# A change to a kernel

A Trainium2 kernel in Tile. Each change is traced through the code before it is run; then its result is given, and at the end why.

## The inputs

From the reference program:

~~~python
D_MODEL = 1024
BATCH = 1
SEQ = 256
DEPTH = 1
MLA_HEADS = 8
MLA_Q_RANK = 384
MLA_KV_RANK = 256
MLA_NOPE = 64
MLA_ROPE = 32
MLA_V = 64
ROPE_BASE = 10000.0
DIFF_HEADS = 4
DIFF_D = 64
IN_SPLITS = (MLA_Q_RANK, MLA_KV_RANK, MLA_ROPE,
             2 * DIFF_HEADS * DIFF_D, 2 * DIFF_HEADS * DIFF_D, DIFF_HEADS * 2 * DIFF_D)
IN_WIDTH = sum(IN_SPLITS)
IN_OFFSETS = tuple(int(v) for v in np.cumsum(IN_SPLITS)[:-1])
REL_BUCKETS = 32
REL_MAX_DIST = 128
MEM_LEN = 256
MEM_HEADS = 4
MEM_HEAD_DIM = D_MODEL // MEM_HEADS
D_FF = 2816
Q_BLOCK = 128
ALPHA = (2.0 * DEPTH) ** 0.25
BETA = (8.0 * DEPTH) ** -0.25
LN_EPS = 1e-5
RMS_EPS = 1e-6
DEPTH_2 = 2
HEAD_DIM = 64
N_HEADS = D_MODEL // HEAD_DIM
HEADS_A = (N_HEADS * 3) // 8
HEADS_B = N_HEADS // 4
HEADS_C = N_HEADS - HEADS_A - HEADS_B
D_A = HEADS_A * HEAD_DIM
D_B = HEADS_B * HEAD_DIM
D_C = HEADS_C * HEAD_DIM
D_MIX = D_A + D_B + D_C
D_PROJ = 2 * D_A + 2 * D_B + 3 * D_C
CONV_A_WIDTH = 31
CONV_C_WIDTH = 3
def setup_inputs(seed=0):
    out = dict(first_inputs(seed))
    for name, value in second_inputs(seed + 1).items():
        if name != "x":
            out[name + "_2"] = value
    for name, value in third_inputs(seed + 2).items():
        if name != "x":
            out[name + "_3"] = value
    return out
def setup_inputs(seed=0):
    import zlib
    import numpy as np
    out = dict(_drawn_inputs(seed))
    spreads = {}
    factors = {'q_norm_g': 8.0,
     'kv_norm_g': 8.0,
     'lam_q1': 3.017,
     'lam_k1': 4.56,
     'lam_q2': 2.973,
     'lam_k2': 4.108,
     'diff_norm_g': 3.338,
     'b_gate': 4.084,
     'norm1_g_3': 8.0,
     'q_norm_g_3': 8.0,
     'k_norm_g_3': 8.0,
     'conv_b_3': 8.0,
     'd_skip_3': 200.0,
     'ssd_norm_g_3': 8.0,
     'norm2_g_3': 8.0,
     'w_peer_q_3': 3.755,
     'peer_keys1_3': 3.769,
     'peer_keys2_3': 3.819,
     'peer_u_3': 4.098,
     'peer_v_3': 3.735}
    for name, (base, spread) in spreads.items():
        noise = np.random.default_rng([zlib.crc32(name.encode()), seed]).standard_normal(out[name].shape)
        drawn = base * np.exp(spread * noise) if base else spread * noise
        out[name] = __import__('jax').numpy.asarray(drawn.astype(out[name].dtype))
    for name, factor in factors.items():
        out[name] = (out[name] * factor).astype(out[name].dtype)
    return out
~~~

## The kernel

This version passes the check below. Parts that the changes do not touch are left out, as marked.

~~~python
import math
from contextlib import ExitStack
import numpy as np
import concourse.bass as bass
from concourse import mybir
F32 = mybir.dt.float32
F32R = mybir.dt.float32r
BF16 = mybir.dt.bfloat16
U32 = mybir.dt.uint32
AF = mybir.ActivationFunctionType
OP = mybir.AluOpType
AX = mybir.AxisListType
# ... lines 13 to 23 left out
        self.K, self.k, self.at = K, k, 0.0
    def __call__(self, us):
        self.at = max(self.at, self.K.now - 3000) + us * self.k
# ... lines 27 to 38 left out
    def __init__(self, hi, lo, ready=False):
# ... lines 40 to 47 left out
    def at(self, k, s=slice(None)):
        return self.p[0][:, k, s], self.p[1][:, k, s]
class LayerNorm:
    def __init__(self, K, xs, i, a, eps, T=True):
        self.K, self.xs, self.i, self.a, self.eps, self.T = K, xs, i, a, eps, T
        self.ys, self.xT = [], None
    def load(self):
        K = self.K
        self.g = K.bcast(2 * self.i, 1024, "lg", K.big, bufs=1)
        self.b = K.bcast(2 * self.i + 1, 1024, "lb", K.big, bufs=1)
    def fin(self, t, acc):
# ... lines 59 to 63 left out
        for n in range(2):
            c = slice(n * 512, n * 512 + 512)
            nc.vector.scalar_tensor_tensor(r[:, c], self.xs[t][:, c], self.a, acc[n], op0=OP.mult, op1=OP.add)
            nc.vector.bn_stats(st[:, n], r[:, c])
        mv, rs = K.ln_rs(st, 2, self.eps)
        y = K.t([128, 1024], f"x{t}", K.xp)
        for n in range(2):
            c = slice(n * 512, n * 512 + 512)
            nc.vector.scalar_tensor_tensor(y[:, c], r[:, c], mv[:, 0:1], self.g[:, c], op0=OP.subtract, op1=OP.mult)
        for n in range(2):
            c = slice(n * 512, n * 512 + 512)
            nc.vector.scalar_tensor_tensor(y[:, c], y[:, c], rs[:, :1], self.b[:, c], op0=OP.mult, op1=OP.add)
        self.ys.append(y)
        if self.T:
            K.spawn(K.tchain(y, t, self.xT), L_LN)
class Gated:
    def __init__(self, K, ya):
        self.K, self.ya, self.xT = K, ya, None
# ... lines 82 to 99 left out
class RmsNorm:
    def __init__(self, K, xs, row, half=False, final=None, last=False, spill=None):
        self.K, self.xs, self.row, self.half, self.final, self.last, self.spill = K, xs, row, half, final, last, spill
    def load(self):
        K = self.K
# ... lines 105 to 107 left out
    def fin(self, t, acc):
# ... lines 109 to 111 left out
        for n in range(2):
            c = slice(n * 512, n * 512 + 512)
            if self.half:
                K.nc.vector.scalar_tensor_tensor(x[:, c], acc[n], 0.5, x[:, c], op0=OP.mult, op1=OP.add)
            else:
                K.nc.vector.tensor_tensor(x[:, c], acc[n], x[:, c], op=OP.add)
        lat = L_RMS
        if self.final is not None:
            lat += L_RMS
            rs = K.rms_rs(x)
            for n in range(2):
                c = slice(n * 512, n * 512 + 512)
                K.nc.vector.scalar_tensor_tensor(x[:, c], x[:, c], rs, self.gf[:, c], op0=OP.mult, op1=OP.mult)
# ... lines 125 to 127 left out
class Kern:
    def __init__(self, tc, A):
        self.tc, self.nc, self.A = tc, tc.nc, A
        self.now, self.tasks = 0.0, []
        self.made, self.coming = {}, []
# ... lines 133 to 152 left out
    def spawn(self, gen, wait=None):
        self.tasks.append([self.cond(wait), gen])
# ... lines 155 to 185 left out
    def pool(self, ctx, name, bufs, **kw):
        return ctx.enter_context(self.tc.tile_pool(name=name, bufs=bufs, **kw))
    def open_base(self, ctx):
        self.const = self.pool(ctx, "const", 1)
        self.sm = self.pool(ctx, "sm", 2)
        self.xt0 = self.pool(ctx, "xt0", 1)
        self.flip = 0
        self.ps = self.pool(ctx, "ps", 8, space=PSUM)
        nc = self.nc
        self.ident = self.const.tile([128, 128], F32, name="ident")
        nc.gpsimd.memset(self.ident, 0.0)
        nc.gpsimd.affine_select(out=self.ident, in_=self.ident, compare_op=OP.not_equal, fill=1.0, base=0,
                                pattern=[[-1, 128]], channel_multiplier=1)
# ... lines 199 to 205 stand in the diff
        self.base = self.wh, self.wl
        self.rings = [self.base]
    def more_weights(self, ctx, n, share=False):
        w = self.pool(ctx, "w2h", n), self.pool(ctx, "w2l", n)
        if share:
            self.rings = [self.base, w]
            ctx.callback(setattr, self, "rings", [self.base])
        return w
# ... lines 214 to 217 left out
    def W(self, src, kg, cb, pool=None, eng=None):
        nc = self.nc
        key = src.tensor.name, src.offset
        if key in self.made:
            return self.made.pop(key)
        n = kg * cb
        if pool is None:
            pool = self.rings[0]
            self.rings = self.rings[1:] + [pool]
        wh, wl = pool
        eng = eng or self.one
        raw = self.wr.tile([128, 2048], F32, name="wraw", tag="wraw")
        nc.sync.dma_start(raw[:, :n], src)
        kk = max(1, 1024 // cb)
        parts = []
        for i, k0 in enumerate(range(0, kg, kk)):
            m = min(kk, kg - k0) * cb
            h = wh.tile([128, 1024], F32R, name="whi", tag="whi")
            l = wl.tile([128, 1024], F32R, name="wlo", tag="wlo")
            r = raw[:, k0 * cb:k0 * cb + m]
            nc.scalar.activation(h[:, :m], r, AF.Copy)
            eng[i % len(eng)].tensor_tensor(l[:, :m], r, h[:, :m].bitcast(F32), op=OP.subtract)
            parts.append((h, l))
        def get(k, c0=0, c1=cb):
            h, l = parts[k // kk]
            o = (k % kk) * cb
            return h[:, o + c0:o + c1], l[:, o + c0:o + c1]
        return get
    def ahead(self):
        for src, kg, cb in self.coming:
            self.made[src.tensor.name, src.offset] = self.W(src, kg, cb, self.base)
        self.coming = []
# ... lines 250 to 253 left out
    def hl(self, src, hi, lo, eng=None):
        self.nc.scalar.activation(hi, src, AF.Copy)
        (eng or self.nc.vector).tensor_tensor(lo, src, hi.bitcast(F32), op=OP.subtract)
    def fm256(self, xT, w, kt=8, ncol=2):
        p = self.bank([128, 2, 256])
        for b in range(ncol):
            for k in range(kt):
                self.mm3(p[:, b], w(k, b * 128, b * 128 + 128), xT.at(k), k == 0, k == kt - 1)
            yield
        return p
    def tm_w(self, name, nb, kt=8, kg=4, cb=512, lead=(), pool=None):
        return [self.W(self.A[name][lead + (g, nb)], kg, cb, pool) for g in range(kt // kg)]
    def tm_t(self, xT, ws, t, kt=8, cb=512):
        p = self.bank([128, 512])
        kg = kt // len(ws)
        for k in range(kt):
            self.mm3(p[:, :cb], xT.at(k, ts(t)), ws[k // kg](k % kg), k == 0, k == kt - 1)
        return p
# ... lines 272 to 277 left out
    def rstd(self, ms, n, scale, eps, tag="rs"):
        v = self.t([128, 32], tag + "e")
        r = self.t([128, 32], tag)
        self.nc.gpsimd.tensor_scalar(v[:, :n], ms, scale, eps, op0=OP.mult, op1=OP.add)
        self.nc.gpsimd.tensor_tensor(r[:, :n], v[:, :n], self.nhalf[:, :n], op=OP.pow)
        return r
    def ln_rs(self, st, nb, eps):
        mv = self.t([128, 2], "mv")
        self.nc.vector.bn_aggr(mv, st[:, :nb])
        return mv, self.rstd(mv[:, 1:2], 1, 1.0, eps)
# ... lines 288 to 291 left out
    def new_xT(self, last=False):
        self.flip = 0 if last else 1 - self.flip
        xt = self.xt1 if self.flip else self.xt0
        return XT(xt.tile([128, 8, 256], F32R, name="xh", tag="xh"),
                  xt.tile([128, 8, 256], F32R, name="xl", tag="xl"))
    def to_T(self, h, n, t, xT, k0=0):
# ... lines 298 to 310 left out
    def rms_rs(self, x):
# ... lines 312 to 319 left out
        nc.gpsimd.tensor_scalar(v, ms[:, 0:1], ms[:, 1:2], 1e-6, op0=OP.add, op1=OP.add)
        nc.gpsimd.tensor_tensor(r, v, self.nhalf[:, :1], op=OP.pow)
        return r
    def rms_to_T(self, x, t, g, xT, lat):
        rs = self.rms_rs(x)
        h = self.t([128, 1024], "hn", self.big)
        for j in range(2):
            c = slice(j * 512, j * 512 + 512)
            self.nc.vector.scalar_tensor_tensor(h[:, c], x[:, c], rs, g[:, c], op0=OP.mult, op1=OP.mult)
        self.spawn(self.tchain(h, t, xT), lat)
# ... lines 330 to 336 stand in the diff
        NF, TM, TAIL = 11, 2, 3
        acc = [[None, None], [None, None]]
        def weights(f, pool=None, eng=None):
            return [self.W(A[n][lead + (0, f)], 8, 256, pool, eng) for n in (n1, n3)]
# ... lines 341 to 353 left out
        pools = self.base, self.w2
        ws = [weights(0, pools[0])]
        for t in range(2):
            yield xT.ev[t]
            for f in range(TM):
                if f == len(ws):
                    ws.append(weights(f, pools[f], self.two))
                p = self.bank([128, 2, 256])
                for i, w in enumerate(ws[f]):
# ... lines 363 to 365 left out
                self.spawn(turn(glu(p), t, hs[f]), L_GLU)
# ... lines 367 to 381 left out
        def down(fs):
            ws = {f: self.W(A[n2][lead + (f, 0)], 2, 1024, self.w2) for f in fs}
# ... lines 384 to 390 left out
            for t in range(2):
                for part in (fs[:-1], fs[-1:]) if last and t == 0 else (fs,):
                    for n in range(2):
                        for f in part:
                            yield hs[f].ev[t]
                            for b in range(2):
                                self.mm3(acc[t][n], hs[f].at(b, ts(t)), ws[f](b, n * 512, n * 512 + 512),
# ... lines 398 to 403 left out
        for f in range(TM, NF):
            hs.append((yield from up(f)))
# ... lines 406 to 410 left out
    def softmax(self, S, nh, nk, scale):
# ... lines 412 to 416 left out
        for h in range(nh):
            nc.scalar.activation(S[:, h, :nk], S[:, h, :nk], AF.Exp, bias=nm[:, h:h + 1], scale=scale,
# ... lines 419 to 421 left out
    def scores4(self, t, nk, pool, mm, evac, halves=False):
# ... lines 423 to 428 left out
        for sl in sets:
            hs = range(4)[sl]
            banks.append(self.bank([128, len(hs), nk]))
# ... lines 432 to 447 left out
    def block1(self):
        nc, A = self.nc, self.A
        xT = self.new_xT()
# ... lines 451 to 456 left out
            yield
        self.spawn(late(), 20000)
        n = LayerNorm(self, xs, 0, 2.0 * ALPHA, 4e-5)
# ... lines 460 to 482 stand in the diff
        raw = self.wr.tile([128, 2048], F32, name="wraw", tag="wraw")
        self.nc.sync.dma_start(raw, src)
        r = raw.rearrange("p (k c) -> p k c", k=8)
# ... lines 486 to 490 left out
    def mixer1(self, xT, prep):
        nc, A = self.nc, self.A
        mm = nc.tensor.matmul
        with ExitStack() as ctx:
# ... lines 495 to 501 stand in the diff
            gd = self.bcast(9, 128, "gd", m1)
            nc.vector.tensor_scalar(gd, gd, 0.8, None, op0=OP.mult)
            bg = m1.tile([128, 16], F32, name="bg")
# ... lines 505 to 520 left out
                self.to_T(cn, 5, t, cT)
                self.done(cT.ev[t], L_HL)
            ws = []
            for t in range(2):
# ... lines 525 to 531 stand in the diff
                        self.mm3(p, xT.at(k, ts(t)), ws[j][k // 3](k % 3), k == 0, k == 7)
# ... lines 533 to 540 stand in the diff
                dst = (qd if c < 2 else kd)[:, 2 * (c % 2):2 * (c % 2) + 2]
                nc.scalar.activation(dst, p, AF.Copy)
            vd = [m1.tile([128, 512], F32, name=f"vd{t}") for t in range(2)]
            ws = self.tm_w("w_in_v", 0)
            for t in range(2):
                p = self.tm_t(xT, ws, t)
                nc.scalar.activation(vd[t], p, AF.Copy)
                yield
            qT = m1.tile([96, 8, 256], F32, name="qT")
            kT = m1.tile([96, 8, 256], F32, name="kT")
            vm = [m1.tile([128, 8, 64], F32, name=f"vm{t}") for t in range(2)]
            qt = [self.t([128, 8, 96], f"qt{t}", a1) for t in range(2)]
            kt = [self.t([128, 8, 96], f"kt{t}", a1) for t in range(2)]
# ... lines 554 to 571 left out
            for t in range(2):
                kr = ca[t][:, None, 640:672]
                a, b = rope(kr, t, 1)
                nc.vector.tensor_tensor(kt[t][:, :, 64:], a.to_broadcast([128, 8, 32]), b.to_broadcast([128, 8, 32]),
                                        op=OP.add)
            yield cT.ev
            for j in range(2):
                w = self.W(A["w_q_b"][0, j], 3, 384)
                for t in range(2):
# ... lines 581 to 586 left out
                    if j == 1:
                        a, b = rope(qt[t][:, :, 64:], t, 8)
                        nc.vector.tensor_tensor(qt[t][:, :, 64:], a, b, op=OP.add)
                        self.spawn(turn(qt[t], qT, t), 3000)
            for j in range(2):
                w = self.W(A["w_kv_b"][0, j], 2, 512)
                for t in range(2):
# ... lines 594 to 597 left out
                    nc.scalar.activation(kt[t][:, 4 * j:4 * j + 4, :64], p[:, :, :64], AF.Copy)
                    nc.scalar.activation(vm[t][:, 4 * j:4 * j + 4], p[:, :, 64:], AF.Copy)
                    yield
                    if j == 1:
                        self.spawn(turn(kt[t], kT, t), 1500)
            yield lambda: left.n == 4
            pA.close()
            b1 = self.pool(ctx, "b1", 1)
            self.sp = self.pool(ctx, "sp", 3)
            mask = b1.tile([128, 256], F32, name="mask")
# ... lines 608 to 614 stand in the diff
            nlam = prep["nlam"]
            S3, pv1 = Sem(3), Sem(1)
            oT = XT(b1.tile([128, 4, 256], F32R, name="oTh"), b1.tile([128, 4, 256], F32R, name="oTl"))
            sc = 96 ** -0.5
            def latent_attn(g):
                P = []
                for t in range(2):
# ... lines 622 to 625 left out
                    def evac(S, p, sl, hs):
                        nc.vector.scalar_tensor_tensor(S[:, sl, :nk], p, sc,
                                                       mk[:, None, :].to_broadcast([128, len(hs), nk]),
                                                       op0=OP.mult, op1=OP.add)
# ... lines 630 to 634 left out
                    P.append(S)
# ... lines 636 to 641 left out
            odT = XT(b1.tile([128, 4, 256], F32R, name="odTh"), b1.tile([128, 4, 256], F32R, name="odTl"))
            ods = {}
            def diff_attn(t, g):
                nk = 128 * (t + 1)
                def score(p, h):
                    b = slice(64 * (h % 2), 64 * (h % 2) + 64)
                    j = 2 * g + h // 2
                    self.mm(p, qd[b, j, ts(t)], kd[b, j, :nk], True, True)
                def evac(S, p, sl, hs):
                    nc.vector.scalar_tensor_tensor(S[:, sl, :nk], p, 0.125,
                                                   bias[:, 4 * g:4 * g + 4, 256 - nk:][:, sl], op0=OP.mult, op1=OP.add)
# ... lines 653 to 655 left out
                for i in range(2):
# ... lines 657 to 659 left out
                    nc.vector.scalar_tensor_tensor(S[:, 2 * i, :nk], S[:, 2 * i, :nk], rc[:, 2 * i:2 * i + 1],
                                                   S[:, 2 * i + 1, :nk], op0=OP.mult, op1=OP.add)
# ... lines 662 to 666 left out
                for i in range(2):
# ... lines 668 to 672 left out
                    qs.append(q)
# ... lines 674 to 682 left out
                o = self.t([128, 4, 128], "od", b1)
# ... lines 684 to 688 left out
                rs = self.rstd(ms, 4, 1.0 / 128, 1e-6)
                for hd in range(4):
                    nc.vector.scalar_tensor_tensor(o[:, hd], o[:, hd], rs[:, hd:hd + 1], gd, op0=OP.mult, op1=OP.mult)
# ... lines 692 to 694 left out
            for t in range(2):
                for g in range(2):
                    self.spawn(diff_attn(t, g))
            for g in range(2):
                self.spawn(latent_attn(g))
            gate = b1.tile([128, 8, 256], F32, name="gate")
            g2 = [self.t([128, 1024], "hn", self.big).rearrange("p (j c) -> p j c", j=4) for _ in range(2)]
            gates = [gate[:, j] for j in range(8)] + [g[:, j] for g in g2 for j in range(4)]
            for c in range(8):
                w = self.W(A["w_gate"][0, c], 8, 256)
                p = yield from self.fm256(xT, w)
                for b in range(2):
                    j = 2 * c + b
                    nc.scalar.activation(gates[j], p[:, b], AF.Tanh, bias=bg[:, j:j + 1], scale=0.5)
                    nc.vector.tensor_scalar(gates[j], gates[j], 0.5, 0.5, op0=OP.mult, op1=OP.add)
            mixT = self.new_xT()
            for cb in range(2):
                wd = self.W(A["w_up_diff"][0, cb], 4, 512)
                wm = self.W(A["w_up_mla"][0, cb], 4, 512)
                ps = [self.bank([128, 2, 256]) for _ in range(4)]
                for i, w, src in ((1, wd, odT), (0, wm, oT)):
                    yield src.ev
                    for f in range(4):
                        for k in range(4):
                            self.mm3(ps[f][:, i], w(k, f * 128, f * 128 + 128), src.at(k), k == 0, k == 3)
                        if i == 0:
                            j = 4 * cb + f
                            a = self.t([128, 2, 256], "ga", b1, bufs=1)
                            nc.vector.tensor_tensor(a[:, 0], gates[j], ps[f][:, 0], op=OP.mult)
                            nc.vector.tensor_tensor(a[:, 1], gates[8 + j], ps[f][:, 1], op=OP.mult)
                            nc.vector.tensor_tensor(a[:, 0], a[:, 0], a[:, 1], op=OP.add)
# ... lines 726 to 730 left out
    def causal_out(self, P, v, oT, j, Ssem, lock):
# ... lines 732 to 736 left out
        for h in range(4):
            if h > 1:
                pv(h - 2)
            q.append(self.causal_pT(P[0][:, h], P[1][:, h], self.sp))
# ... lines 741 to 749 left out
    def out_proj(self, xT, name, nxt, n=6):
        with ExitStack() as ctx:
            w2 = self.more_weights(ctx, n)
            yield from self.out_proj_(xT, name, nxt, [self.base] + [w2 if n > 2 * i else self.base for i in range(3)])
    def out_proj_(self, xT, name, nxt, pools):
        nxt.load()
        acc = [[self.bank([128, 512]) for _ in range(2)] for _ in range(2)]
        for grp in ([0], [1], [2, 3]):
            ws = [self.W(self.A[name][kp, 0], 2, 1024, pools[kp]) for kp in grp]
            if grp[-1] == 3:
                self.ahead()
            for t in range(2):
                yield xT.ev[t]
                for n in range(2):
                    for kp, w in zip(grp, ws):
# ... lines 765 to 773 left out
    def prepare(self, prep):
# ... lines 775 to 781 left out
        nc.vector.tensor_reduce(s[:, :2], pr, axis=AX.X, op=OP.add)
        nc.scalar.activation(s[:, 2:4], s[:, 0:2], AF.Exp)
        r = self.t([128, 1], "nlam", self.const)
        nc.vector.tensor_tensor(r, s[:, 3:4], s[:, 2:3], op=OP.subtract)
        nc.vector.tensor_scalar(r, r, -(0.8 - 0.6 * math.exp(0.0)), None, op0=OP.add)
# ... lines 787 to 808 left out
    def mem_attn(self, xT, mp):
        nc, A = self.nc, self.A
# ... lines 811 to 814 left out
        for name, src, dst in (("mem_w_k", mT, kT), ("mem_w_q", xT, qT)):
            for c in range(4):
                w = self.W(A[name][0, c], 8, 256)
                yield src.ev
                p = yield from self.fm256(src, w)
# ... lines 820 to 836 left out
        for t in range(2):
            self.spawn(attn(t), 1500)
        for j in range(2):
            ws = self.tm_w("mem_w_v", j)
            for t in range(2):
                p = self.tm_t(mT, ws, t)
# ... lines 843 to 854 left out
        for h in range(4):
# ... lines 856 to 861 left out
            qs.append(q)
# ... lines 863 to 865 left out
        for e in oT.ev:
            self.done(e, L_HL)
        return oT
# ... lines 869 to 884 stand in the diff
    def mixer2(self, xT, l, nxt):
        nc, A = self.nc, self.A
        c0 = 16 + l * 111
        col = lambda i, j=None: self.cols[:, c0 + i:c0 + (i + 1 if j is None else j)]
# ... lines 889 to 895 stand in the diff
            nc.sync.dma_start(ws, A["w_sT_2"][l])
            nc.gpsimd.affine_select(out=ws, in_=ws, compare_op=OP.is_ge, fill=0.0, base=0,
                                    pattern=[[0, 4], [1, 128]], channel_multiplier=-1)
            bs = m.tile([128, 4], F32, name="bs")
            nc.sync.dma_start(bs, A["b_sT_2"][l])
            gb = self.bcast(19 + l, 512, "gb", m)
            def spatial(t, pb):
                u = self.t([128, 512], "bu", m2)
# ... lines 904 to 912 stand in the diff
                    self.mm(p[:, h], ws[:, h], v[:, h * 64:h * 64 + 64], True, True)
                o = self.t([128, 256], "bo", m2)
                for h in range(4):
                    c = slice(h * 64, h * 64 + 64)
                    nc.vector.scalar_tensor_tensor(o[:, c], p[:, h], bs[:, h:h + 1], u[:, c], op0=OP.add, op1=OP.mult)
# ... lines 918 to 932 stand in the diff
                    src = av[:, j, k:k + 256]
                    if k == 0:
                        nc.vector.tensor_scalar(cv[:, j], src, wk, col(93 + j), op0=OP.mult, op1=OP.add)
                    else:
                        nc.vector.scalar_tensor_tensor(cv[:, j], src, wk, cv[:, j], op0=OP.mult, op1=OP.add)
# ... lines 938 to 940 left out
            def norm_a(t):
# ... lines 942 to 945 left out
                mv, rs = self.ln_stats(pf, 384, 1e-5)
                y = self.t([128, 384], "ay", m2)
                nc.vector.tensor_scalar(y, pf, mv[:, 0:1], rs[:, :1], op0=OP.subtract, op1=OP.mult)
# ... lines 949 to 952 left out
                y = self.t([128, 384], "ay", m2).rearrange("p (j c) -> p j c", j=3)
                for j in range(3):
                    nc.scalar.activation(y[:, j], p[:, j], AF.Silu, scale=col(96 + j), bias=col(99 + j))
# ... lines 956 to 964 stand in the diff
                nc.scalar.activation(hv, p[:, 0], AF.Copy, scale=0.5)
                nc.vector.scalar_tensor_tensor(av[:, j, 30:], th, 1.0, hv, op0=OP.add, op1=OP.mult)
                self.spawn(taps(j))
            for t in range(2):
                self.spawn(norm_a(t), lambda: left.n == 3)
            self.spawn(spatial(1, self.tm_t(xT, wb, 1)))
# ... lines 971 to 973 left out
            for j in range(3):
                w = self.W(A["w_in_cx_2"][l, 0, j], 8, 256, eng=ge)
                p = yield from self.fm256(xT, w)
# ... lines 977 to 979 left out
            for j0, n in ((0, 2), (2, 1)):
                w = self.W(A[f"w_in_cb{n}_2"][l, 0, 0], 8, 128 * n, eng=ge)
                p = yield from self.fm256(xT, w, ncol=n)
                for i in range(n):
# ... lines 984 to 986 left out
                    for k in (1, 2):
                        nc.vector.scalar_tensor_tensor(x, cc[:, j, k:k + 256], col(102 + 3 * j + k), x,
                                                       op0=OP.mult, op1=OP.add)
# ... lines 990 to 995 left out
            for grp, pool in (((3, 4), self.base), ((5, 6), self.base), ((7, 0, 1, 2), wx)):
                ws = [self.W(A["w_out_2"][l, k, 0], 1, 1024, pool, ge) for k in grp]
                if pool is wx:
                    self.ahead()
                for t in range(2):
                    for n in range(2):
                        for k, w in zip(grp, ws):
# ... lines 1003 to 1009 left out
    def block3(self, xs, xT):
        nc, A = self.nc, self.A
        xd = self.tc.dram_tile([256, 1024], F32, name="xres")
        with ExitStack() as ctx:
# ... lines 1014 to 1023 left out
            for t in range(2):
                for n in range(2):
                    c = slice(n * 512, n * 512 + 512)
                    nc.vector.tensor_tensor(mixed[t][:, c], mixed[t][:, c], acc[t][n], op=OP.mult)
                    nc.vector.tensor_tensor(mixed[t][:, c], mixed[t][:, c], ya[t][:, c], op=OP.add)
                self.spawn(self.tchain(mixed[t], t, mixT), 2500)
# ... lines 1030 to 1032 left out
    def gates3(self, name, xT, dst):
        nc = self.nc
        for n in range(2):
            c = slice(n * 512, n * 512 + 512)
            ws = self.tm_w(name, n)
            for t in range(2):
                p = self.tm_t(xT, ws, t)
                nc.scalar.activation(dst[t][:, c], p, AF.Tanh, scale=0.5)
                nc.vector.tensor_scalar(dst[t][:, c], dst[t][:, c], 0.5, 0.5, op0=OP.mult, op1=OP.add)
                yield
    def moba(self, xT, ctx, p3, ya):
# ... lines 1044 to 1050 stand in the diff
                       allow_small_or_imprecise_dtypes=True)
        nc.gpsimd.affine_select(out=dist, in_=dist, compare_op=OP.is_ge, fill=-NEG, base=128,
                                pattern=[[-1, 256]], channel_multiplier=1)
        oT = self.new_xT()
        def qk(p, t, dst, gc, ev):
# ... lines 1056 to 1060 left out
            nc.vector.tensor_reduce(ms, sq, axis=AX.X, op=OP.add)
            rs = self.rstd(ms, 8, 1.0 / 64, 1e-6)
            nc.vector.tensor_tensor(x, x, rs[:, :8, None].to_broadcast([128, 8, 64]), op=OP.mult)
# ... lines 1064 to 1070 left out
        def attn(hf, g, qT, kT, v):
            P = []
            for t in range(2):
# ... lines 1074 to 1078 left out
                def evac(S, p, sl, hs):
                    for i, h in enumerate(hs):
                        slope = 2.0 ** (-8.0 * (8 * hf + 4 * g + h + 1) / 16)
                        nc.vector.scalar_tensor_tensor(S[:, h, :nk], dist[:, 256 - nk:], -8.0 * slope,
                                                       p[:, i], op0=OP.mult, op1=OP.add)
# ... lines 1084 to 1088 left out
                P.append(S)
            yield L_SM
            yield from self.causal_out(P, lambda h: (v[0][:, 4 * g + h], v[1][:, 4 * g + h]), oT, 4 * hf + 2 * g, S3, pv1)
            left.put()
        for hf in range(2):
            dst = [self.t([128, 4, 256], n + "T", a2) for n in "qk"]
            evs = [Event() for _ in range(4)]
            ws = [self.tm_w("w_in_q_3", hf, pool=self.base), self.tm_w("w_in_k_3", hf, pool=wx)]
            for t in range(2):
                yield xT.ev[t]
                for i in range(2):
                    yield from X3.take()
                    p = self.tm_t(xT, ws[i], t)
                    self.spawn(qk(p, t, dst[i], self.c3 + 192 + i, evs[2 * t + i]))
                    yield
            if hf == 0:
                dt = yield from self.ssd_dt(xT, p3, S3)
            v = [self.t([128, 8, 64], f"v{t}", a2) for t in range(2)]
            ws = self.tm_w("w_in_v_3", hf)
            for t in range(2):
                p = self.tm_t(xT, ws, t)
                nc.scalar.activation(v[t].rearrange("p h d -> p (h d)"), p, AF.Copy)
                yield
            for g in range(2):
                self.spawn(attn(hf, g, *dst, v), evs)
# ... lines 1114 to 1118 left out
    def ssd_dt(self, xT, p3, S3):
        nc, A = self.nc, self.A
# ... lines 1121 to 1125 left out
        w = self.W(A["w_in_dt_3"][0, 0], 8, 32)
# ... lines 1127 to 1129 left out
        def rest():
# ... lines 1131 to 1133 left out
            nc.scalar.activation(x, p[:32], AF.Identity, bias=sc[:, 0:1])
# ... lines 1135 to 1138 left out
            nc.vector.tensor_scalar(u, e, 1.0, None, op0=OP.add)
            nc.vector.tensor_scalar(d, u, -1.0, None, op0=OP.add)
            nc.vector.tensor_scalar(z, d, 0.0, None, op0=OP.is_equal)
            nc.vector.tensor_tensor(d, d, z, op=OP.add)
# ... lines 1143 to 1147 left out
            nc.vector.tensor_tensor(r, r, z, op=OP.add)
            nc.vector.scalar_tensor_tensor(r, x, 0.0, r, op0=OP.max, op1=OP.add)
            nc.vector.tensor_scalar(d, r, ea, -1.0, op0=OP.mult, op1=OP.mult)
            nc.vector.memset(e, 1.0)
            nc.vector.tensor_tensor_scan(u, e, d, 0.0, op0=OP.mult, op1=OP.add)
# ... lines 1153 to 1161 left out
        self.spawn(rest())
        yield
        return dtT, nac, acd
    def ssd(self, xT, ctx, dt, mixed):
        nc, A = self.nc, self.A
        dtT, nac, acd = dt
        s1 = self.pool(ctx, "s1", 1)
# ... lines 1169 to 1175 stand in the diff
        tri = s1.tile([128, 3, 128], F32, name="tri")
        nc.gpsimd.memset(tri, 1.0)
        for i in (0, 2):
            nc.gpsimd.affine_select(out=tri[:, i], in_=tri[:, i], compare_op=OP.is_ge, fill=0.0, base=0,
# ... lines 1180 to 1184 left out
        def conv(p, j, dst):
            nc.scalar.activation(dst, p, AF.Identity, scale=ch[:, 4 * j + 3:4 * j + 4], bias=ch[:, 128 + j:129 + j])
            for k in (2, 1, 0):
                s = 3 - k
                nc.vector.scalar_tensor_tensor(dst[:, s:], p[:, :256 - s], ch[:, 4 * j + k:4 * j + k + 1], dst[:, s:],
                                               op0=OP.mult, op1=OP.add)
        def silu2(x):
            th = self.t([128, 2, 256], "th2", s1)
            nc.scalar.activation(th, x, AF.Tanh)
            nc.vector.scalar_tensor_tensor(x, th, 1.0, x, op0=OP.add, op1=OP.mult)
        def rest(g, bc, xs, z):
# ... lines 1196 to 1200 left out
            for r in range(4):
                h = 4 * g + r
                m = self.t([128, 3, 128], "m", s4)
                nc.vector.tensor_scalar(m[:, 0:2], ab[:, r].rearrange("p (a b) -> p a b", a=2), nac[:, 0, h:h + 1], 0.0,
                                        op0=OP.add, op1=OP.min)
                nc.vector.tensor_scalar(m[:, 2], ab[:, r, 128:], nac[:, 1, h:h + 1], 0.0, op0=OP.add, op1=OP.min)
                nc.scalar.activation(m, m, AF.Exp)
                ms.append(m)
# ... lines 1209 to 1212 left out
            cb = self.t([128, 3, 128], "cb", s2)
            nc.vector.tensor_tensor(cb, p, tri, op=OP.mult)
            for m in ms:
                nc.gpsimd.tensor_tensor(m, m, cb, op=OP.mult)
# ... lines 1217 to 1232 left out
            for i in range(2):
                d = c3 + 176 + 2 * g + i
                nc.vector.scalar_tensor_tensor(yy[:, i], xs[:, i], self.cols[:, d:d + 1], y[:, i],
                                               op0=OP.mult, op1=OP.add)
            nc.vector.tensor_tensor(yy, yy, z, op=OP.mult)
# ... lines 1238 to 1244 stand in the diff
                for i in range(2):
                    self.mm(p[:, t], sq[:, i, ts(t)], ones, i == 0, i == 1)
            mean = self.t([128, 2], "msy")
            nc.vector.tensor_copy(mean, p[:, 0:2, 0])
            rs = self.rstd(mean, 2, 1.0 / 256, 1e-6, "ry")
            dg = self.t([128, 2, 128], "dg", s2)
            for t in range(2):
                nc.vector.tensor_scalar(dg[:, t], self.ident, rs[:, t:t + 1], None, op0=OP.mult)
# ... lines 1253 to 1273 left out
        for g in range(8):
# ... lines 1275 to 1278 left out
            w = self.W(A["w_in_bc_3"][0, g], 8, 256)
            p = yield from self.fm256(xT, w)
# ... lines 1281 to 1283 left out
            w = self.W(A["w_in_xs_3"][0, g], 8, 256)
            p = yield from self.fm256(xT, w)
# ... lines 1286 to 1288 left out
            w = self.W(A["w_in_z_3"][0, g], 8, 256)
            p = yield from self.fm256(xT, w)
            nc.scalar.activation(z, p, AF.Copy, scale=0.5)
            silu2(z)
            self.spawn(rest(g, bc, xs, z))
# ... lines 1294 to 1296 left out
    def peer(self, xT, xd, out):
        nc, A = self.nc, self.A
        with ExitStack() as ctx:
            self.open_weights(ctx, 2, 3, 3)
# ... lines 1301 to 1305 left out
            nc.gpsimd.iota(io, pattern=[[1, 128]], base=0, channel_multiplier=0, allow_small_or_imprecise_dtypes=True)
            oh = self.pool(ctx, "oh", 2)
            actA = pk.tile([128, 64, 256], F32, name="actA")
            def u_pair(c, dst, eng=None):
                w = self.W(A["peer_uT"][0, c], 8, 256, eng=eng)
# ... lines 1311 to 1318 left out
            with ExitStack() as c2:
                tk = self.pool(c2, "tk", 1)
                self.more_weights(c2, 3, True)
# ... lines 1322 to 1370 left out
            for e in range(128):
                if e % 2 == 0:
                    w = self.W(A["peer_v"][e // 2, 0], 2, 1024)
# ... lines 1374 to 1393 left out
            for t in range(2):
                for n in range(2):
                    c = slice(n * 512, n * 512 + 512)
                    nc.vector.tensor_tensor(x[:, t, c], x[:, t, c], acc[t][n], op=OP.add)
                    nc.sync.dma_start(out[ts(t), c], x[:, t, c])
    def scores_peer(self, xT, tk, i1T, i2T, gws, left):
        nc, A = self.nc, self.A
# ... lines 1401 to 1491 left out
def build(tc, A, out, upto=4):
    K = Kern(tc, A)
# ... lines 1494 to 1514 left out
def pack(W, kg, cb):
    K, N = W.shape
# ... lines 1517 to 1521 left out
    A = {}
# ... lines 1523 to 1600 left out
        A[n] = pack(i[n][0], 2, 1024)
# ... lines 1602 to 1615 left out
    A = {k: nc.dram_tensor("in_" + k, v.shape, mybir.dt.from_np(v.dtype), kind="ExternalInput").ap()
         for k, v in arrays.items()}
# ... lines 1618 to 1622 left out
~~~

## The check

Each version is built for the chip and then run in the instruction-level simulator with its race detector on. The run must end, and the outputs must be finite and agree with the reference within bounds. A version can fail by a data race, a semaphore race, a deadlock, NaN or inf, wrong values, a read of memory that it has not written, or a refusal by the build. The simulator fills memory that was never written with NaN and refuses most reads of bytes that still belong to an earlier tile. Tile gives a tile its slot at its first write; tiles of one tag take their slots in the order in which the code first writes them, while other ready work may be reordered; a deadlock over slots is found when the kernel is built. The race detector takes semaphore waits and drains, with what follows from them, as order. Queue order serves between TensorE's matmuls and transposes, except in the row-tile case below; on another engine it does not order a compute instruction's write after an earlier compute instruction's read, whatever the distance. It also counts as data races, when nothing orders them, two engines on one PSUM bank and 32-partition quadrant, reads included; two matmuls from different row tiles of one tiling mode into one bank and quadrant; and two Pool instructions in which different Q7 cores both read or both write the same 16 partitions, the cores being counted from each operand's start partition. A wait on an engine's compute instruction covers its earlier compute instructions. Most reads of SBUF or PSUM bytes last written under another tensor's name are refused, padding included.

## Change 1, to the kernel above

~~~diff
--- before.py
+++ after.py
@@ -199,7 +199,7 @@
         self.c3 = 238
         self.nhalf = self.const.tile([128, 32], F32, name="nhalf")
         nc.vector.memset(self.nhalf, -0.5)
-    def open_weights(self, ctx, raw=3, hi=4, lo=4):
+    def open_weights(self, ctx, raw=3, hi=6, lo=6):
         self.wr = self.pool(ctx, "wr", raw)
         self.wh = self.pool(ctx, "wh", hi)
         self.wl = self.pool(ctx, "wl", lo)
@@ -330,7 +330,7 @@
     def ffn(self, xT, n1, n3, n2, nxt, lead=()):
         with ExitStack() as ctx:
             self.hp = self.pool(ctx, "hp", 4)
-            self.w2 = self.more_weights(ctx, 8)
+            self.w2 = self.more_weights(ctx, 6)
             yield from self.ffn_(xT, n1, n3, n2, nxt, lead)
     def ffn_(self, xT, n1, n3, n2, nxt, lead):
         nc, A = self.nc, self.A
@@ -460,23 +460,23 @@
         prep = {}
         self.spawn(self.prepare(prep), 60000)
         wa = A["w_in_a"]
-        self.coming = [(wa[0, 0][:, k * 336:k * 336 + m * 336], m, 336) for k, m in ((0, 3), (3, 3), (6, 2))]
+        self.coming = [(wa[0, j][:, k * 336:k * 336 + m * 336], m, 336) for j in range(2) for k, m in ((0, 3), (3, 3), (6, 2))]
         yield from self.ffn(xT, "ffn1_w1", "ffn1_w3", "ffn1_w2", n)
         n, n0 = LayerNorm(self, n.ys, 1, ALPHA, 1e-5), n
         mixT = yield from self.mixer1(n0.xT, prep)
-        self.coming = [(A["mem_w_k"][0, c], 8, 256) for c in range(2)]
+        self.coming = [(A["mem_w_k"][0, c], 8, 256) for c in range(3)]
         yield from self.out_proj(mixT, "w_o", n)
         with ExitStack() as ctx:
             mp = self.pool(ctx, "memp", 1)
             self.sp = self.pool(ctx, "sp", 2)
-            self.more_weights(ctx, 4, True)
+            self.more_weights(ctx, 2, True)
             n, n0 = LayerNorm(self, n.ys, 2, ALPHA, 1e-5), n
             oT = yield from self.mem_attn(n0.xT, mp)
-        self.coming = [(A[k][0, 0], 8, 256) for k in ("ffn2_w1", "ffn2_w3")]
+        self.coming = [(A[k][0, f], 8, 256) for k, f in (("ffn2_w1", 0), ("ffn2_w3", 0), ("ffn2_w1", 1))]
         yield from self.out_proj(oT, "mem_w_o", n)
         n0 = n
         n = LayerNormRms(self, n0.ys, 3, 2.0 * ALPHA, 4e-5, 10)
-        self.coming = [(A[k][0, 0, 0], 8, 256) for k in ("ffn1_w_gate_2", "ffn1_w_up_2")]
+        self.coming = [(A[k][0, 0, f], 8, 256) for k, f in (("ffn1_w_gate_2", 0), ("ffn1_w_up_2", 0), ("ffn1_w_gate_2", 1))]
         yield from self.ffn(n0.xT, "ffn2_w1", "ffn2_w3", "ffn2_w2", n)
         return n.ys, n.xT
     def load_T(self, src, xT):
@@ -495,7 +495,6 @@
             m1 = self.pool(ctx, "m1", 1)
             pA = ExitStack()
             a1 = self.pool(pA, "a1", 1)
-            wx = self.more_weights(pA, 3, True)
             rot = a1.tile([128, 2, 2, 32], F32, name="rot")
             nc.sync.dma_start(rot, A["rope"])
             gq = self.bcast(8, 640, "gq", a1)
@@ -525,7 +524,7 @@
                 yield xT.ev[t]
                 for j in range(2):
                     if t == 0:
-                        ws.append([self.W(A["w_in_a"][0, j][:, k * 336:(k + m) * 336], m, 336, self.base if 3 * j + k < 4 else wx)
+                        ws.append([self.W(A["w_in_a"][0, j][:, k * 336:(k + m) * 336], m, 336, self.base)
                                    for k, m in ((0, 3), (3, 3), (6, 2))])
                     p = self.bank([128, 512])[:, :336]
                     for k in range(8):
@@ -533,8 +532,9 @@
                     nc.scalar.activation(ca[t][:, j * 336:(j + 1) * 336], p, AF.Copy)
                     yield
                 self.spawn(latent(t))
-            qd = m1.tile([128, 4, 256], F32, name="qd")
-            kd = m1.tile([128, 4, 256], F32, name="kd")
+            other = self.xt0 if self.flip else self.xt1
+            qkd = other.tile([128, 8, 256], F32, name="qkd", tag="xl")
+            qd, kd = qkd[:, 0:4], qkd[:, 4:8]
             for c in range(4):
                 w = self.W(A["w_in_qk"][0, c], 8, 256)
                 p = yield from self.fm256(xT, w)
@@ -608,7 +608,7 @@
             nc.gpsimd.memset(mask, 0.0)
             nc.gpsimd.affine_select(out=mask, in_=mask, compare_op=OP.is_ge, fill=NEG, base=128,
                                     pattern=[[-1, 256]], channel_multiplier=1)
-            bias = b1.tile([128, 8, 256], F32, name="bias")
+            bias = other.tile([128, 8, 256], F32, name="bias", tag="xh")
             rows = prep["rows"]
             nc.sync.dma_start(bias, bass.AP(tensor=rows.tensor, offset=rows.offset + 127,
                                             ap=[[510, 128], [128 * 511, 8], [1, 256]]))
@@ -869,16 +869,16 @@
     def block2(self, xs, xT):
         for l in range(2):
             n = RmsNorm(self, xs, 11 + 4 * l, True)
-            self.coming = [(self.A["w_in_b_2"][l, g, 0], 4, 512) for g in range(2)]
+            self.coming = [(self.A["w_in_b_2"][l, g, 0], 4, 512) for g in range(2)] + [(self.A["w_in_a_2"][l, 0, 0], 8, 256)]
             yield from self.ffn(xT, "ffn1_w_gate_2", "ffn1_w_up_2", "ffn1_w_down_2", n, (l,))
             n, n0 = RmsNorm(self, xs, 12 + 4 * l), n
-            self.coming = [(self.A[k][l, 0, 0], 8, 256) for k in ("ffn2_w_gate_2", "ffn2_w_up_2")]
+            self.coming = [(self.A[k][l, 0, f], 8, 256) for k, f in (("ffn2_w_gate_2", 0), ("ffn2_w_up_2", 0), ("ffn2_w_gate_2", 1))]
             yield from self.mixer2(n0.xT, l, n)
             n, n0 = RmsNorm(self, xs, 14, True) if l == 0 else RmsNorm(self, xs, 21, True, 18), n
             if l == 0:
-                self.coming = [(self.A[k][1, 0, 0], 8, 256) for k in ("ffn1_w_gate_2", "ffn1_w_up_2")]
+                self.coming = [(self.A[k][1, 0, f], 8, 256) for k, f in (("ffn1_w_gate_2", 0), ("ffn1_w_up_2", 0), ("ffn1_w_gate_2", 1))]
             else:
-                self.coming = [(self.A["w_in_q_3"][g, 0], 4, 512) for g in range(2)]
+                self.coming = [(self.A[k][g, 0], 4, 512) for k, g in (("w_in_q_3", 0), ("w_in_q_3", 1), ("w_in_k_3", 0))]
             yield from self.ffn(n0.xT, "ffn2_w_gate_2", "ffn2_w_up_2", "ffn2_w_down_2", n, (l,))
             xT = n.xT
         return xs, xT
@@ -889,7 +889,7 @@
         with ExitStack() as ctx:
             m = self.pool(ctx, "mx", 1)
             m2 = self.pool(ctx, "mx2", 2)
-            wx = self.more_weights(ctx, 6, True)
+            wx = self.more_weights(ctx, 4, True)
             mixT = self.new_xT()
             eb, ec, ea = ([Event(), Event()] for _ in range(3))
             ws = m.tile([128, 4, 128], F32, name="ws")
@@ -904,9 +904,8 @@
                 nc.scalar.activation(u, pb, AF.Gelu_apprx_tanh)
                 v = u[:, 256:]
                 mv, rs = self.ln_stats(v, 256, 1e-5)
-                nc.vector.tensor_scalar(v, v, mv[:, 0:1], rs[:, :1], op0=OP.subtract, op1=OP.mult)
-                nc.vector.tensor_tensor(v, v, gb[:, :256], op=OP.mult)
-                nc.vector.tensor_tensor(v, v, gb[:, 256:], op=OP.add)
+                nc.vector.scalar_tensor_tensor(v, v, mv[:, 0:1], gb[:, :256], op0=OP.subtract, op1=OP.mult)
+                nc.vector.scalar_tensor_tensor(v, v, rs[:, :1], gb[:, 256:], op0=OP.mult, op1=OP.add)
                 yield 6000
                 p = self.bank([128, 4, 64])
                 for h in range(4):
@@ -918,15 +917,16 @@
                 yield 2500
                 self.to_T(o, 2, t, mixT, 3)
                 self.done(eb[t], L_HL)
-            wb = self.tm_w("w_in_b_2", 0, lead=(l,))
+            ge = (nc.gpsimd,)
+            wb = self.tm_w("w_in_b_2", 0, lead=(l,), pool=self.base)
+            wa = [self.W(A["w_in_a_2"][l, 0, j], 8, 256, wx if j else self.base, ge) for j in range(3)]
             yield xT.ev[0]
-            self.spawn(spatial(0, self.tm_t(xT, wb, 0)))
+            self.spawn(spatial(0, self.tm_t(xT, wb, 0)), 12000)
             yield
             av = m.tile([128, 3, 30 + 256], F32, name="av")
             nc.gpsimd.memset(av[:, :, :30], 0.0)
             cv = m.tile([128, 3, 256], F32, name="cv")
             left = Sem(0)
-            ge = (nc.gpsimd,)
             def taps(j):
                 for k in range(31):
                     wk = col(31 * j + k)
@@ -956,9 +956,8 @@
                 self.hl(y, mixT[0][:, 0:3, ts(t)], mixT[1][:, 0:3, ts(t)])
                 self.done(ea[t], 3000)
             for j in range(3):
-                w = self.W(A["w_in_a_2"][l, 0, j], 8, 256, wx)
                 yield xT.ev
-                p = yield from self.fm256(xT, w)
+                p = yield from self.fm256(xT, wa[j])
                 th = self.t([128, 256], "th", m2)
                 hv = self.t([128, 256], "hv", m2)
                 nc.scalar.activation(th, p[:, 1], AF.Tanh, scale=0.5)
@@ -1044,7 +1043,7 @@
         nc, A = self.nc, self.A
         a1 = self.pool(ctx, "ma", 1)
         a2 = self.pool(ctx, "mb", 2)
-        wx = self.more_weights(ctx, 4, True)
+        wx = self.more_weights(ctx, 2, True)
         S3, X3, pv1, left = Sem(3), Sem(3), Sem(1), Sem(0)
         dist = a1.tile([128, 256], F32, name="dist")
         nc.gpsimd.iota(dist, pattern=[[-1, 256]], base=128, channel_multiplier=1,
@@ -1169,7 +1168,6 @@
         s2 = self.pool(ctx, "s2", 2)
         s3 = self.pool(ctx, "s3", 3)
         s4 = self.pool(ctx, "s4", 4)
-        wo = self.more_weights(ctx, 2)
         c3 = self.c3
         ch = s1.tile([128, 160], F32, name="ch")
         nc.vector.tensor_scalar(ch, self.cols[:, c3:c3 + 160], 0.5, None, op0=OP.mult)
@@ -1238,7 +1236,7 @@
             sq = self.t([128, 2, 256], "ysq", s2)
             nc.scalar.activation(sq, yy, AF.Square)
             yield from oroom.take()
-            w = self.W(A["w_ssd_o_3"][g, 0], 2, 1024, wo)
+            w = self.W(A["w_ssd_o_3"][g, 0], 2, 1024)
             yield 3000
             p = self.bank([128, 4, 128])
             for t in range(2):
~~~

### Trace

1. The hunks in order.
- `open_weights`: default `hi`/`lo` go from 4 to 6, so base `whi`/`wlo` have 6 slots each of 4 KiB.
- `ffn`: `w2` goes from 8 to 6.
- `block1`: longer `coming` lists, and mem_attn's shared pool goes from 4 to 2.
- `mixer1`: `wx` is removed, `w_in_a` goes all to base, `qd`/`kd` move to `other` tag `xl`, `bias` to `other` tag `xh`.
- `block2`: three W's ahead instead of two.
- `mixer2`: `wx` goes from 6 to 4, two vector ops replace three, `wa` is loaded early, `spatial(0)` starts later.
- `moba`: `wx` goes from 4 to 2.
- `ssd`: `wo` is removed and `w_ssd_o_3` uses the ring.

2. Slots per W follow from `kk = max(1, 1024 // cb)`. An 8x256 weight has kk=4 and 2 parts. A 4x512 has kk=2 and 2 parts. A 2x1024 has kk=1 and 2 parts. A 3x336 or 2x336 has 1 part. A 3x384 has kk=2 and 2 parts. Each part takes one `whi` and one `wlo` slot.

3. Space. Base grows by 2*2*4 = 16 KiB. In `ffn`, `w2` shrinks by 16 KiB, net zero. mem_attn, `mixer2`, `moba` and `ssd` each give back 16 KiB. `mixer1` gives back 24 KiB of `wx` plus 16 KiB of `qd`, `kd` and `bias`. `out_proj` grows by 16 KiB, to base 48 + `w2` 48, the same weight total as `ffn`, which also holds `hp`. Space is not the suspicion.

4. `ffn`. Does `down` fit 6 slots? `TAIL` is 3, and three f's of 2 slots are 6. The calls to `down` are left out, so a larger `fs` cannot be excluded. At the start, `weights(0)` takes 4 base slots. The third prepared entry takes 2 more base slots, and the remaining `weights(1)` member takes 2 in `w2`. Keys agree: `A[k][0, 0, f]` equals `lead + (0, f)` with `lead` (0,).

5. `ahead` in `out_proj_`. With n=6 the pools are base, w2, w2, w2. kp 0 takes 2 base slots, its matmuls are emitted in group [0], and the three others take 6 in `w2`. The 6 prepared slots follow kp 0's last read, so no cycle forms.

6. `mixer1` weights. The `coming` slices `k*336 : k*336+m*336` start at the same offsets as `k*336:(k+m)*336`, and j separates the offsets. Six parts fill base exactly. All are read at t=0 and t=1 before `w_in_qk` needs a slot. Later, `wd` and `wm` together hold 4 of 6. That fits.

7. `qkd` and `bias`. With `self.flip` 1 the current xT lies in `xt1`, so `other` is `xt0`, and the reverse. The earlier occupant is the previous xT, whose readers are in the finished ffn. c = 0..3 writes qkd planes 0:2, 2:4, 4:6, 6:8, all bytes on 128 partitions. The bias DMA writes [128, 8, 256] whole. `mixT = self.new_xT()` takes the same slots later, and `mixT`'s data depends on `odT`, for which the code waits with `yield src.ev`. The scores that read qd, kd and bias precede that event. Operands stay F32 in SBUF. No stale read follows.

8. mem_attn. c=0,1,2 come from `made` (6 base slots). c=3 reuses c=0's slots. `tm_w("mem_w_v", j)` takes 2 in one ring and 2 in the other, and the 2-slot ring holds exactly one W. It fits.

9. `mixer2`. `wb` takes 4 base slots and `wa[0]` 2, all prepared. `wa[1]` and `wa[2]` take 4 of 4 in `wx`. `w_in_cx_2` first asks base for slots after `tm_t(xT, wb, 1)`. The output groups take 2 and 2 in base, then four one-part weights in `wx` (4), then 6 prepared slots in base after the base groups' matmuls. The fused operations compute (v-mean)*g, then *rs+b, equal to the old order up to rounding, with in-place elementwise SBUF operands. `spatial(0)` only holds one PSUM bank longer; nothing shown that it needs depends on the delay.

10. `moba`, hf=0. `tm_w("w_in_q_3", 0, pool=self.base)` pops two W's, and `w_in_k_3` g=0 is popped too: 6 base slots. `w_in_k_3` g=1 goes to `wx`, 2 of 2. It fits.

11. `moba`, hf=1. The keys (g, 1) are not in `made`. q takes 4 base slots. `tm_w("w_in_k_3", hf, pool=wx)` makes two W's of 2 parts in `wx`, which needs 4 `whi` and 4 `wlo`, while `more_weights(ctx, 2, True)` gives 2. So g=1's first write waits until one of g=0's tiles is released, that is, after every reader of that tile.

12. Who reads g=0? `p = self.tm_t(xT, ws[i], t)` runs for t=0 and t=1, each with k=0..3 on g=0 and k=4..7 on g=1. At t=0, k=4 needs g=1. g=1 needs the t=1 matmuls k=0..3, which come later in the code.

13. Can the t=1 half be moved ahead? It goes to another bank, so data alone does not forbid it. However, PSUM tiles of one tag are first written in code order. `X3` is Sem(3): takes go to q0, k0, q1, and k1 must wait for one `qk` task to finish before its bank is emitted. While that wait runs, the spawned `qk` for k0 advances too. If it emits its transposes into a bank before k1, that first write depends on k0's finished sum, hence on g=1, and k1's bank may not be written before it. The cycle is then g=1, release of g=0, k1's matmuls, k0's transpose bank, k0's sum, g=1. The body of `qk` is partly left out, so the exact emission is not visible, but the 4-into-2 shortage is.

14. `ssd`. `w_ssd_o_3` now takes ring slots while `rest` waits 3000. Its matmuls need no later weight, and the weights emitted before it have their matmuls emitted, except those that the code outside `rest` is still using, such as the current g's. No separate cycle appears.

15. Ranking. The `moba` hf=1 shortage is structural: two weights needed together by one accumulation in a pool that holds one. Only a reordering of t=1's half chain ahead of t=0's could save it, and bank order works against that. The build is expected to find a slot deadlock. The unseen `fs` size in `down` would fail in the same way. The moved `qkd` and `bias` close by `yield src.ev`.

Verdict before the run: it deadlocks (chance of passing: 12 in 100).

### Result

The version deadlocked.

~~~text
DeadlockException: Deadlock detected!
Tile whi_17154 (needed by I-17156, InstActivation from kernel.py::238) is waiting for a slot of tag 'whi' (without tag= or offset=, a tile's tag is its name) of pool 'w2h' (bufs=2); all of that tag's slots are held by whi_17144, whi_17148.
Tile wraw_17565 (needed by I-17566, InstDMACopy from kernel.py::230) is waiting for a slot of tag 'wraw' (without tag= or offset=, a tile's tag is its name) of pool 'wr' (bufs=3); all of that tag's slots are held by wraw_17152, wraw_17464, wraw_17555.
If the tiles on a line above must be live at the same time, raise bufs= for their tag or give some of them another tag.
  line 1617, in kernel: with _tile.TileContext(nc) as tc:
~~~

## Trying a fix

Step 11 found it: whi_17144 and whi_17148 fit g=0's two parts in `wx` (w2h, bufs=2), and whi_17154 is g=1's first; wraw_17565 waits behind that. Placing g=0 in base fills its 6 slots beside q and leaves g=1 exactly 2.

~~~diff
--- before.py
+++ after.py
@@ -1093,5 +1093,6 @@
             dst = [self.t([128, 4, 256], n + "T", a2) for n in "qk"]
             evs = [Event() for _ in range(4)]
-            ws = [self.tm_w("w_in_q_3", hf, pool=self.base), self.tm_w("w_in_k_3", hf, pool=wx)]
+            ws = [self.tm_w("w_in_q_3", hf, pool=self.base),
+                  [self.W(A["w_in_k_3"][g, hf], 4, 512, b) for g, b in enumerate((self.base, wx))]]
             for t in range(2):
                 yield xT.ev[t]
~~~

Both halves now hold q's 4 and k's 2 slots in base and k's last 2 in `wx`. At hf=1 the matmuls on the earlier `w_in_v_3` weights are already emitted, so all 6 base slots can come free. Space does not change, and hf=0 still pops its prepared weights. The remaining risk lies later: `w_ssd_o_3` shares the ring across a delay, and left-out lines could hide another shortage or a race. Chance of passing: 75 in 100.

The patched version passed the check.

The run confirms that no deadlock over slots remains and that the check passes; the patched version was not run on a chip. The patch cures the fault and keeps the smaller `wx`. It gives up room in base: at hf=1 the key half g=0 now needs two slots there, which earlier weights have to release first. The message names no weight, but the patch changes only where g=0 is placed and the deadlock goes, which bears out that its tiles are those of g=0 and g=1.

## Why change 1 failed

The deciding rule is Tile's release rule: a slot comes free only after every accessor of its tile. One accumulation in `tm_t` reads both halves of the key weight, and t=1 reads the first half again, so in the order of the code both halves have to be resident together. Before the change `more_weights(ctx, 4, True)` gave `wx` room for all four parts, whether or not any had been prepared.

On a chip. The build stops while the instructions are being ordered, so no program exists and nothing reaches a chip.

The trace in hindsight. Steps 11 and 12 decided it, and they hold. Step 13, the argument that t=1 cannot run first, rests on the left-out body of `qk`; the message confirms the deadlock but does not show that bank cycle. Step 4 left open how many f's `down` receives. The patched version keeps `more_weights(ctx, 6)` in `ffn` and passes, so that doubt closes. The changes in steps 7, 9 and 14 also stand in the patched version, though no run tested one of them alone.

To carry over. When a weight pool is shrunk because some weights are now loaded ahead, count the parts again for the loop trip in which nothing is prepared, here hf=1, and compare them with `bufs` of the pool they go to, for all halves that later code still reads when the last half is first needed.
